# A change to a kernel

A Trainium2 kernel in raw Bass. Each change is traced through the code before it is run; then its result is given, and at the end why.

## The inputs

From the reference program:

~~~python
D_MODEL = 1024
BATCH = 1
SEQ = 2048
DEPTH = 1
N_META = 16
RWKV_WIDTH = D_MODEL // 2
HEAD_DIM = 64
RWKV_HEADS = RWKV_WIDTH // HEAD_DIM
W_LORA = 64
A_LORA = 64
G_LORA = 128
RWKV_PROJ = 3 * RWKV_WIDTH + W_LORA + A_LORA + G_LORA
RWKV_SPLITS = [RWKV_WIDTH, 2 * RWKV_WIDTH, 3 * RWKV_WIDTH, 3 * RWKV_WIDTH + W_LORA, 3 * RWKV_WIDTH + W_LORA + A_LORA]
GN_EPS = 64e-5
S5_WIDTH = D_MODEL // 2
S5_GROUP = 16
S5_GROUPS = S5_WIDTH // S5_GROUP
S5_STATE = 64
N_BRANCH = 2
PROJ_WIDTH = RWKV_PROJ + S5_WIDTH + N_BRANCH * D_MODEL
D_FF = 2816
CONV_W = 3
RMS_EPS = 1e-6
kernel_name = "rwkv7_s5_gated_hybrid_block"
~~~

The reference program's inputs, by name, type and shape:

~~~text
x: float32 [1, 2048, 1024]
meta_tokens: float32 [16, 1024]
norm_mix_pre: float32 [1, 1024]
norm_mix_post: float32 [1, 1024]
w_in: float32 [1, 1024, 4352]
rwkv_shift_mu: float32 [1, 1792]
rwkv_w0: float32 [1, 512]
rwkv_w_up: float32 [1, 64, 512]
rwkv_a0: float32 [1, 512]
rwkv_a_up: float32 [1, 64, 512]
rwkv_g_up: float32 [1, 128, 512]
rwkv_k_k: float32 [1, 512]
rwkv_k_a: float32 [1, 512]
rwkv_r_k: float32 [1, 8, 64]
rwkv_ln_gain: float32 [1, 512]
rwkv_ln_bias: float32 [1, 512]
rwkv_w_branch: float32 [1, 512, 1024]
s5_lambda_re: float32 [1, 32, 64]
s5_lambda_im: float32 [1, 32, 64]
s5_log_dt: float32 [1, 32]
s5_b_re: float32 [1, 32, 64, 16]
s5_b_im: float32 [1, 32, 64, 16]
s5_c_re: float32 [1, 32, 16, 64]
s5_c_im: float32 [1, 32, 16, 64]
s5_d: float32 [1, 512]
s5_w_glu: float32 [1, 512, 2048]
w_out: float32 [1, 1024, 1024]
norm_ffn_pre: float32 [1, 1024]
norm_ffn_post: float32 [1, 1024]
ffn_w_up: float32 [1, 1024, 5632]
ffn_conv_w: float32 [1, 3, 2816]
ffn_conv_b: float32 [1, 2816]
ffn_w_down: float32 [1, 2816, 1024]
~~~

## The kernel

This version passes the check below. Parts that the changes do not touch are left out, as marked.

~~~python
import math
from contextlib import ExitStack
import concourse.bass as bass
from concourse import mybir
F32 = mybir.dt.float32
F32R = mybir.dt.float32r
BF16 = mybir.dt.bfloat16
ALU = mybir.AluOpType
ACT = mybir.ActivationFunctionType
P = 128
D_MODEL, SEQ, N_META = 1024, 2048, 16
T = N_META + SEQ
KD = D_MODEL // P
SLOTS = 2
# ... lines 15 to 32 left out
M_FF = D_FF // P
# ... lines 34 to 49 left out
def norm_transpose(nc, name, sems, psum, src, gain_rows, x_hi, x_lo, ident):
    ROWS, UNITS, TURNS = 4, 3, 4
    TILES = [(t, t * P, min(P, T - t * P)) for t in range(-(-T // P))]
    rows_loaded, gain_loaded, squares_done, std_ready, rstd_ready, unit_ready, turned, hi_ready, lo_ready, eps_ready = sems(
        name, [("rows_loaded", ROWS), "gain_loaded", "squares_done", "std_ready", "rstd_ready", "unit_ready", "turned",
               "hi_ready", "lo_ready", "eps_ready"])
    with ExitStack() as ctx:
        sb = lambda n, shape, dt: ctx.enter_context(nc.sbuf_tensor(f"{name}_{n}", shape, dt))
        rows = sb("rows", [P, ROWS, D_MODEL], F32)
        unit = sb("unit", [P, UNITS, D_MODEL], F32)
        gains = sb("gains", [P, D_MODEL], F32)
# ... lines 61 to 97 left out
        def _(dve):
# ... lines 99 to 109 left out
            def low(t, at, n):
                dve.wait_ge(hi_ready, t + 1)
                nc.vector.tensor_tensor(x_lo[:, :, at:at + n], turned_ps(t, n), x_hi[:, :, at:at + n].bitcast(F32), ALU.subtract).then_inc(lo_ready, 1)
# ... lines 113 to 133 left out
def in_projection(nc, name, sems, psum, x_hi, x_lo, w_tiles, mu, s5_small, s5_bc, s5_tab, s5_u, s5_y, rwkv_out, gate_out, ident):
    (weight_loaded, split_hi, split_lo, products_done, evacuated, difference_ready, mixed_ready, stored, pad_ready, s5_stored) = sems(name, [
        "weight_loaded", "split_hi", "split_lo", "products_done", "evacuated", "difference_ready", "mixed_ready",
        ("stored", 2), "pad_ready", ("s5_stored", 2)])
    (small_loaded, act_small, small_ready, setup_own, setup_done, toep_zeroed, bc_loaded, b_products, b_ready, out_products, out_built,
     in_products, in_built, cs_products, cs_built, rho_copied, kernel_done, kernel_copied, skip_made, kernel_ready, e_turned, e_ready, tab_stored) = sems(name + "_tab", [
# ... lines 140 to 142 left out
    (tab_loaded, u_loaded, starts_cleared, injected, driven, inject_used, summed, scanned, state_ready, y_done, y_ready, y_stored) = sems(name + "_scan", [
# ... lines 144 to 151 left out
    with ExitStack() as ctx:
        sb = lambda n, shape, dt=F32: ctx.enter_context(nc.sbuf_tensor(f"{name}_{n}", shape, dt))
        weight = sb("weight", [P, KD, P])
        w_hi = sb("w_hi", [P, SLOTS, KD, P], F32R)
        w_lo = sb("w_lo", [P, SLOTS, KD, P], F32R)
# ... lines 157 to 191 left out
        TILES = M_S5 + M_RWKV + M_GATE
        LAST = TILES // 2 - 1
# ... lines 194 to 199 left out
        def tile_loop(eng, body, after_rwkv=None):
# ... lines 201 to 220 left out
        def _(sp):
            def load(m):
# ... lines 223 to 225 left out
                sp.dma_start(weight[:], w_tiles[bass.ds(m, 1)].rearrange("o p k c -> p (o k) c")).then_inc(weight_loaded, 16)
# ... lines 227 to 232 left out
            def store_rwkv(m, v):
                sp.wait_ge(mixed_ready, m + 1 + SLOTS - FIRST_RWKV)
                sp.dma_start(rwkv_out[bass.ds(m - FIRST_RWKV, 1)].rearrange("o p t -> p (o t)"), mixed[:, v, :]).then_inc(stored[v], 16)
            def store_gate(m, v):
                sp.wait_ge(evacuated, m * N_BLOCKS + 2 * N_BLOCKS)
                sp.dma_start(gate_out[bass.ds(m - FIRST_GATE, 1)].rearrange("o p t -> p (o t)"), mixed[:, v, :]).then_inc(stored[v], 16)
# ... lines 239 to 262 left out
            for v in range(SLOTS):
                sp.sem_inc(stored[v], 16)
# ... lines 265 to 298 left out
            for v in range(SLOTS):
                sp.wait_ge(stored[v], 16 * (M_RWKV + M_GATE) // 2 + 16)
# ... lines 301 to 357 left out
        def _(act):
# ... lines 359 to 361 left out
            def split(m, v):
                if isinstance(m, int) and m >= TILES:
                    return
                act.wait_ge(weight_loaded, 16 * m + 16)
                act.wait_ge(products_done, (m + 1) * N_BLOCKS)
                nc.scalar.activation(w_hi[:, v], weight[:], ACT.Copy).then_inc(split_hi, 1)
# ... lines 368 to 376 left out
            def tables(k):
# ... lines 378 to 380 left out
                nc.scalar.activation(in_table, psum[:, 5, :].rearrange("p (g c) -> p g c", g=TWO), ACT.Copy).then_inc(e_ready, 1)
# ... lines 382 to 385 left out
            def tile(m, i, v, kind):
# ... lines 387 to 396 left out
                else:
                    act.wait_ge(stored[v], 16 * (i - S5_END) + 16)
                for n in range(N_BLOCKS):
                    act.wait_ge(products_done, (m + SLOTS) * N_BLOCKS + n + 1)
                    done = psum[:, bank(v, n), 0:N_TOK]
                    if kind == "s5":
                        by_place = mixed[:, v, :].rearrange("p (a c) -> p c a", a=S5_CHUNK)[:, n * N_CHUNKS:(n + 1) * N_CHUNKS, :]
                        nc.scalar.activation(by_place, done.rearrange("p (c a) -> p c a", a=S5_CHUNK), ACT.Copy).then_inc(evacuated, 1)
                    elif kind == "rwkv":
                        nc.scalar.activation(pre[:, 2 + n * N_TOK:2 + (n + 1) * N_TOK], done, ACT.Copy).then_inc(evacuated, 1)
# ... lines 407 to 418 left out
        def _(dve):
# ... lines 420 to 424 left out
            def split(m, v):
# ... lines 426 to 428 left out
                V.tensor_tensor(w_lo[:, v], weight[:], w_hi[:, v].bitcast(F32), ALU.subtract).then_inc(split_lo, 1)
# ... lines 430 to 618 left out
            def tile(m, i, v, kind):
# ... lines 620 to 626 left out
                if kind == "rwkv":
# ... lines 628 to 630 left out
                    dve.wait_ge(stored[v], 16 * (i - S5_END) + 16)
                    V.tensor_tensor(mixed[:, v, :], pre[:, 1:1 + T], pre[:, 2:2 + T], ALU.subtract).then_inc(difference_ready, 1)
# ... lines 633 to 645 left out
def rwkv_prepare(nc, name, sems, psum, proj, lora, cols, prep, bonus_out, gate_out, chunk_decay):
    (loaded, ups_loaded, low_loaded, lora_ready, constants_ready, zeroed, ones_ready,
# ... lines 648 to 650 left out
     shifted, role_a, kk_a, role_b, rk_ready, bonus_ready, roles_stored, bonus_stored, gate_stored) = sems(name, [
# ... lines 652 to 665 left out
    with ExitStack() as ctx:
        sb = lambda n, shape, dt=F32: ctx.enter_context(nc.sbuf_tensor(f"{name}_{n}", shape, dt))
# ... lines 668 to 678 left out
        def units(first=0, last=UNITS):
# ... lines 680 to 753 left out
        def _(act):
# ... lines 755 to 760 left out
            def first_steps(s, j, h, n):
# ... lines 762 to 778 left out
                A.activation(blocks(gate[:, h, 0:n]), banks_of("g", n), ACT.Copy).then_inc(gate_ready, 1)
# ... lines 780 to 788 left out
            for s, j, h, n in units():
# ... lines 790 to 796 left out
                A.activation(chunk_decay[:, j, c0:c0 + (CHUNKS - FIRST if h else FIRST)], sig[:, slot, ends], ACT.Copy).then_inc(chunk_copied, 1)
# ... lines 798 to 805 left out
        def _(dve):
# ... lines 807 to 813 left out
            V.memset(mask[:, N_META:T:CHUNK], 0.0).then_inc(constants_ready, 1)
# ... lines 815 to 830 left out
            for s, j, h, n in units():
# ... lines 832 to 857 left out
                first = N_META if h == 0 else 0
                V.tensor_scalar(role_of(ROLE_A)[:, first:n:CHUNK], kk_[:, first:n:CHUNK], -1.0, None, ALU.mult).then_inc(role_a, 1)
# ... lines 860 to 863 left out
def rwkv_chunks(nc, name, sems, psum, prep, v_dram, chunk_decay, masks_dram, bonus_dram, gate_dram, cols, y_hi, y_lo, ident):
    NC_, S = CHUNKS, CHUNK
    LANES, HALF = 2, S // 2
    GROUPS = (NC_ + 1) // LANES
    WIDE = LANES * S
    (masks_loaded, pre_loaded, a_loaded, r_loaded, cleared, main_cleared, late_cleared, eps_set, unit_begun, load_begun, hold_begun) = sems(name, [
        "masks_loaded", "pre_loaded", "a_loaded", "r_loaded", "cleared", "main_cleared", "late_cleared", "eps_set", "unit_begun", "load_begun", "hold_begun"])
    (grams_done, masked, q_init, toks_done, toks_ready, x1_turned, x1_ready, lx_done, q_ready, xq_done, x_ready, xt_turned, xt_ready, held) = sems(name + "_pre", [
        ("grams_done", LANES), ("masked", LANES), ("q_init", LANES), ("toks_done", LANES), ("toks_ready", LANES), ("x1_turned", LANES), ("x1_ready", LANES),
        ("lx_done", LANES), ("q_ready", LANES), ("xq_done", LANES), ("x_ready", LANES), ("xt_turned", LANES), ("xt_ready", LANES), ("held", LANES)])
    (w_values, w_done, w_ready, u_done, u_ready, m_done, m_half, m_ready, y_state, y_done, y_ready, norm_own, sq_ready, std_done, normed, y_turned, y_flat,
     post_loaded, affine_ready, shifted, scaled, hi_ready, lo_ready) = sems(name + "_main", [
        "w_values", "w_done", "w_ready", "u_done", "u_ready", "m_done", "m_half", "m_ready", "y_state", "y_done", "y_ready", "norm_own", "sq_ready", "std_done", "normed",
        "y_turned", "y_flat", "post_loaded", "affine_ready", "shifted", "scaled", "hi_ready", "lo_ready"])
    with ExitStack() as ctx:
        sb = lambda n, shape, dt=F32: ctx.enter_context(nc.sbuf_tensor(f"{name}_{n}", shape, dt))
# ... lines 880 to 917 left out
        split = lambda t: t.rearrange("p (b i) c -> p b (i c)", b=2)
        YT_BANKS, WUM_BANKS = 4, 6
        def unit(first, place=0):
# ... lines 921 to 925 left out
        def at(eng, sem, per, c, n):
            eng.wait_ge(sem, per * c + n)
        def done(eng, sem, per, c):
            if not isinstance(c, int) or c > 0:
                eng.wait_ge(sem, per * c)
# ... lines 931 to 947 left out
        def _(sp):
# ... lines 949 to 970 left out
            def loads_of(g):
# ... lines 972 to 993 left out
                sp.wait_ge(scaled, g - 1)
# ... lines 995 to 1017 left out
            for g in (GROUPS - 2, GROUPS - 1):
                sp.wait_ge(scaled, g)
                load_post(g)
        @block.tensor
        def _(pe):
# ... lines 1023 to 1033 left out
            def products(first, layout, parts, quads=ALL, place=0, across=False, begins=True, ends=True):
                for quad in quads:
                    for p, (in_layout, weights, moving) in enumerate(parts):
                        for b, i, h in QUADS[quad]:
# ... lines 1038 to 1040 left out
                            rows, k = part_of(in_layout, i, h), index_of(in_layout, b, i, h)
# ... lines 1042 to 1158 left out
            def step(g, mains, pres):
# ... lines 1160 to 1248 left out
        def _(dve):
# ... lines 1250 to 1268 left out
            def products(n, lanes, l, last=LEVELS - 1):
                for lane in lanes:
                    at(dve, lx_done[lane], LEVELS, seen(n, lane), l + 1)
                    part = across(lane_unit(lane))[:, :, :, 0:HALF]
                    mask = pairs_of(masks[:, LEVEL + l, 0:HALF].unsqueeze(1).broadcast_to([P, PAIRS, HALF]))
                    if l < last:
                        V.tensor_tensor(pairs_of(q[:, lane]), part, mask, ALU.mult).then_inc(q_ready[lane], 1)
                    else:
                        V.tensor_tensor(even(q_last[:, last_of(lane, l)], l), by_block(part, l), by_block(mask, l), ALU.mult).then_inc(q_ready[lane], 1)
            def updates(n, lanes, l, last=LEVELS - 1):
                for lane in lanes:
# ... lines 1280 to 1283 left out
                    else:
                        done(dve, u_done, 1, u_before(n, lane))
                        V.tensor_tensor(split(x_held[:, lane]), split(x_t[:, lane]), lane_unit(lane), ALU.add).then_inc(x_ready[lane], 1)
# ... lines 1287 to 1294 left out
            def norm_mean(c):
# ... lines 1296 to 1300 left out
                V.tensor_tensor(y[:], y[:], wide_stat(0), ALU.subtract).then_inc(norm_own, 1)
# ... lines 1302 to 1310 left out
            def step(g, mains, pres):
                n = g + 1
                has_a = 0 in mains
                a, b = chunk_of(g, 0), chunk_of(g, 1)
                has_pb = not isinstance(g, int) or g >= 1
                if not pres:
                    state(a, 1)
                    for c in (b - 2, a, b):
                        norm_mean(c)
                        norm_squares(c)
                        norm_divide(c)
                    return
                if has_pb:
                    norm_mean(b - 2)
                masks_of(n, 0)
                first_x(n, 0)
                masks_of(n, 1)
                first_x(n, 1)
                if has_a:
                    state(a, 1)
                products(n, (0,), 0)
                if has_pb:
                    norm_squares(b - 2)
                products(n, (1,), 0)
                for l in range(LEVELS):
                    if l > 0:
                        products(n, pres, l)
                    if l == LEVELS - 1 and has_a:
                        norm_divide(a)
                    updates(n, pres, l)
                    if l == 0 and has_pb:
                        norm_divide(b - 2)
                    if l == 1 and has_a:
                        norm_mean(a)
                    if l == 2 and has_a:
                        norm_squares(a)
                    if l == 3:
                        state(b, 0)
# ... lines 1349 to 1358 left out
        def _(act):
# ... lines 1360 to 1364 left out
            def toks_out(n, lane):
# ... lines 1366 to 1368 left out
                A.activation(toks[:, lane].rearrange("p r (b i) c -> p b r (i c)", b=2),
                             psum[:, YT_BANKS:YT_BANKS + 2, :].rearrange("p b (r x) -> p b r x", r=4), ACT.Copy).then_inc(toks_ready[lane], 1)
            def x1_out(n, lane):
                at(act, x1_turned[lane], 1, seen(n, lane), 1)
                A.activation(split(x_t[:, lane]), lane_unit(lane), ACT.Copy).then_inc(x1_ready[lane], 1)
            def turned_x(n, lanes, l):
                for lane in lanes:
                    at(act, xt_turned[lane], LEVELS - 1, seen(n, lane), l + 1)
                    A.activation(split(x_t[:, lane]), lane_unit(lane), ACT.Copy).then_inc(xt_ready[lane], 1)
            def w_out(c):
                at(act, w_done, 1, c, 1)
                done(act, u_done, 1, c)
                A.activation(pairs_of(w[:]), across(unit(WUM_BANKS)), ACT.Copy).then_inc(w_ready, 1)
            def u_out(c):
                at(act, u_done, 1, c, 1)
                done(act, y_done, 1, c)
                A.activation(pairs_of(u[:]), across(unit(WUM_BANKS)), ACT.Copy).then_inc(u_ready, 1)
            def y_out_of(c):
                at(act, y_done, 1, c, 1)
                done(act, normed, 1, c)
                A.activation(pairs_of(y[:]), across(unit(YT_BANKS)), ACT.Copy).then_inc(y_ready, 1)
# ... lines 1390 to 1395 left out
            def y_flat_out(g, parity, lane):
                at(act, y_turned, 1, chunk_of(g, lane), 2)
                act.wait_ge(lo_ready, g + 1)
                A.activation(flat[:, parity, :, lane * S:(lane + 1) * S].rearrange("p (b i) c -> p b i c", b=2),
                             unit(YT_BANKS).rearrange("p b (i c) -> p b i c", i=2), ACT.Copy).then_inc(y_flat, 1)
# ... lines 1401 to 1404 left out
            def high_part(g, parity):
                act.wait_ge(scaled, g + 1)
                A.activation(y_hi[:, :, bass.ds(g * WIDE, WIDE)], flat[:, parity], ACT.Copy).then_inc(hi_ready, 1)
            def step(g, parity, mains, pres):
# ... lines 1409 to 1475 left out
        def _(pool):
# ... lines 1477 to 1493 left out
            def gained(g, parity):
# ... lines 1495 to 1500 left out
                G.tensor_tensor(y_g, y_g, post[:, 0], ALU.mult).then_inc(scaled, 1)
                pool.wait_ge(hi_ready, g + 1)
                G.tensor_tensor(y_lo[:, :, at_cols], y_g, y_hi[:, :, at_cols].bitcast(F32), ALU.subtract).then_inc(lo_ready, 1)
            def step(g, parity, mains, pres):
                if pres:
                    hold(g + 1, 0)
                if not isinstance(g, int) or g >= 1:
                    gained(g - 1, 1 - parity)
                if pres:
                    hold(g + 1, 1)
                else:
                    gained(g, parity)
            hold(0, 1)
            pairs_of_groups(pool, step)
def branch_mix(nc, name, sems, psum, ya_hi, ya_lo, a_first, yb_dram, w_tiles, gates, mix_out):
    act_loaded, act_split_hi, act_split_lo, weight_loaded, split_hi, split_lo, a_done, glu_done, a_mixed, sig_ready, za_used, \
        term_ready, mixed_ready, gate_a_loaded, gate_b_loaded, stored = sems(name, [
            ("act_loaded", 2), "act_split_hi", "act_split_lo", "weight_loaded", "split_hi", "split_lo", "a_done", "glu_done", "a_mixed", "sig_ready", "za_used",
            "term_ready", "mixed_ready", "gate_a_loaded", ("gate_b_loaded", 2), ("stored", 2)])
    with ExitStack() as ctx:
        sb = lambda n, shape, dt: ctx.enter_context(nc.sbuf_tensor(f"{name}_{n}", shape, dt))
# ... lines 1522 to 1524 left out
        w_hi = sb("w_hi", [P, SLOTS, 3, K4, P], F32R)
        w_lo = sb("w_lo", [P, SLOTS, 3, K4, P], F32R)
# ... lines 1527 to 1533 left out
        LAST = KD // 2 - 1
        HALF = N_BLOCKS // 2
        place_first = lambda x: x.rearrange("p (a c) -> p a c", a=S5_CHUNK)
        by_place = lambda y, k, n: y[:, k, n * N_TOK:(n + 1) * N_TOK].rearrange("p (c a) -> p a c", a=S5_CHUNK)
        def tile_loop(eng, body, first=0):
            with eng.Fori(first, LAST) as i:
                for u in range(SLOTS):
                    body(2 * i + u, i, u)
            for u in range(SLOTS):
                body(2 * LAST + u, LAST, u)
# ... lines 1544 to 1549 left out
        def _(sp):
            for u in range(SLOTS):
                sp.sem_inc(stored[u], 16)
# ... lines 1553 to 1563 left out
            def load_weights(m):
                sp.wait_ge(split_lo, m)
                sp.dma_start(weight[:], w_tiles[bass.ds(m, 1)].rearrange("o p a k c -> p (o a k) c")).then_inc(weight_loaded, 16)
            def store(m, u):
                sp.wait_ge(mixed_ready, m * N_BLOCKS + 2 * N_BLOCKS)
                sp.dma_start(mix_out[bass.ds(m, 1)].rearrange("o p t -> p (o t)"), mixed[:, u, :]).then_inc(stored[u], 16)
            sp.dma_start(weight[:], w_tiles[0:1].rearrange("o p a k c -> p (o a k) c")).then_inc(weight_loaded, 16)
# ... lines 1571 to 1576 left out
            load_weights(1)
            for n in range(3, N_BLOCKS):
                load_activations(n)
            with sp.Fori(0, LAST) as i:
                for u in range(SLOTS):
                    m = 2 * i + u
                    load_gate_a(m + 1)
                    load_weights(m + 2)
# ... lines 1585 to 1592 left out
            for u in range(SLOTS):
                sp.wait_ge(stored[u], 16 * KD // 2 + 16)
        @block.tensor
        def _(pe):
            pe.sem_inc(a_done, SLOTS * N_BLOCKS)
            pe.sem_inc(glu_done, 2 * SLOTS * N_BLOCKS)
            def product(out, u, part, w_y):
                for k in range(K4):
                    for q, (w, y) in enumerate(w_y(k)):
                        mm = nc.tensor.matmul(out, w[:, u, part, k, :], y, start=(k == 0 and q == 0), stop=(k == K4 - 1 and q == 2))
                return mm
            def tile(m, i, u):
                pe.wait_ge(split_hi, m + 1)
                pe.wait_ge(split_lo, m + 1)
                for n in range(N_BLOCKS):
                    pe.wait_ge(a_mixed, m * N_BLOCKS + n + N_BLOCKS - A_BANKS + 1)
                    cols = slice(a_first + n * N_TOK, a_first + (n + 1) * N_TOK)
                    product(psum[:, a_bank(n), 0:N_TOK], u, 0,
                            lambda k: ((w_hi, ya_hi[:, k, cols]), (w_hi, ya_lo[:, k, cols]), (w_lo, ya_hi[:, k, cols]))).then_inc(a_done, 1)
                for n in range(N_BLOCKS):
                    cols = slice(n * N_TOK, (n + 1) * N_TOK)
                    pe.wait_ge(act_split_lo, (n + 1) * K4)
                    for j in range(2):
# ... lines 1616 to 1619 left out
                        product(psum[:, glu_bank(n, j), 0:N_TOK], u, 2 - j,
                                lambda k: ((w_hi, y_hi[:, k, cols]), (w_hi, y_lo[:, k, cols]), (w_lo, y_hi[:, k, cols]))).then_inc(glu_done, 1)
            tile_loop(pe, tile)
        @block.scalar
        def _(act):
            act.sem_inc(sig_ready, 3)
            def split(m, u):
                if isinstance(m, int) and m >= KD:
                    return
                act.wait_ge(weight_loaded, 16 * m + 16)
                act.wait_ge(glu_done, (m + 1) * 2 * N_BLOCKS)
                nc.scalar.activation(w_hi[:, u], weight[:], ACT.Copy).then_inc(split_hi, 1)
            split(0, 0)
            def split_activations(n):
                act.wait_ge(act_loaded[n % 2], 16 * (n // 2) + 16)
                for k in range(K4):
                    nc.scalar.activation(by_place(y_hi, k, n), place_first(raw[n % 2][:, k, :]), ACT.Copy).then_inc(act_split_hi, 1)
            def tile(m, i, u):
# ... lines 1638 to 1640 left out
                split(m + 1, 1 - u)
# ... lines 1642 to 1651 left out
        def _(dve):
# ... lines 1653 to 1655 left out
            def split(m, u):
# ... lines 1657 to 1659 left out
                nc.vector.tensor_tensor(w_lo[:, u], weight[:], w_hi[:, u].bitcast(F32), ALU.subtract).then_inc(split_lo, 1)
            split(0, 0)
            def split_activations(n):
                for k in range(K4):
                    dve.wait_ge(act_split_hi, n * K4 + k + 1)
                    nc.vector.tensor_tensor(by_place(y_lo, k, n), place_first(raw[n % 2][:, k, :]), by_place(y_hi, k, n).bitcast(F32), ALU.subtract).then_inc(act_split_lo, 1)
            def tile(m, i, u):
                dve.wait_ge(stored[u], 16 * i + 16)
# ... lines 1668 to 1674 left out
                split(m + 1, 1 - u)
# ... lines 1676 to 1681 left out
                    dve.wait_ge(glu_done, ((m + SLOTS) * N_BLOCKS + n) * 2 + 2)
                    dve.wait_ge(sig_ready, q + 1 + 3)
                    nc.vector.tensor_tensor(term[:, n % 2, :], psum[:, glu_bank(n, 1), 0:N_TOK], sig[:, n % 2, :], ALU.mult).then_inc(za_used, 1)
                    dve.wait_ge(za_used, q + 1 + 3)
                    nc.vector.tensor_tensor(term[:, n % 2, :], term[:, n % 2, :], gate[:, 1, cols], ALU.mult).then_inc(term_ready, 1)
                    dve.wait_ge(term_ready, q + 1)
                    dve.wait_ge(a_mixed, (m + 2) * N_BLOCKS)
                    nc.vector.tensor_tensor(mixed[:, u, cols], mixed[:, u, cols], term[:, n % 2, :], ALU.add).then_inc(mixed_ready, 1)
            for u in range(SLOTS):
                tile(u, 0, u)
            tile_loop(dve, tile, 1)
def token_projection(nc, name, sems, psum, acts, first_col, w_dram, k_tiles, passes, gain, residual, out, out_first, meta_tile, next_norm=None):
    TILES = SEQ // P
# ... lines 1695 to 1706 stand in the diff
        sb = lambda n, shape, dt: ctx.enter_context(nc.sbuf_tensor(f"{name}_{n}", shape, dt))
        w_hi = sb("w_hi", [P, k_tiles, D_MODEL], F32R)
        w_lo = sb("w_lo", [P, k_tiles, D_MODEL], F32R)
        w_raw = sb("w_raw", [P, RAW, D_MODEL], F32)
        a_raw = sb("a_raw", [P, k_tiles, P], F32)
        a_hi = sb("a_hi", [P, SLOTS, k_tiles, P], F32R)
        a_lo = sb("a_lo", [P, SLOTS, k_tiles, P], F32R)
        rows = sb("rows", [P, SLOTS, D_MODEL], F32)
        squares = sb("squares", [P, D_MODEL], BF16)
        stat = sb("stat", [P, SLOTS, 3], F32)
        eps = sb("eps", [P, 1], F32)
        gains = sb("gains", [P, D_MODEL], F32)
        sums = sb("sums", [P, TILES if passes > 1 else SLOTS, D_MODEL], F32)
        if next_norm:
            next_x, next_gain, ident = next_norm
# ... lines 1722 to 1729 stand in the diff
                    return (part * TILES + TILES, TILES, 0, TILES // 2, N_META, -N_META) if meta_tile and r == TILES else None
                return (r + part * TILES, r, u, i, P, r * P)
            def step(i, u):
                after = args(i + u, 1 - u)
                if ahead and after:
                    ahead(*after)
                if body:
                    body(*args(i, u))
            for i in range(first):
                step(i, 0)
                step(i, 1)
            with eng.Fori(first, LAST) as i:
# ... lines 1742 to 1748 stand in the diff
            return ap.rearrange("p a b -> p (a b)")
        @block.sync
        def _(sp):
            for u in range(SLOTS):
                sp.sem_inc(stored[u], 16)
            def load_acts(part, r, n, token):
                sp.wait_ge(acts_lo, r + (part * TILES + 1))
                src = acts[part * k_tiles:(part + 1) * k_tiles, :, bass.ds(token + first_col, n)]
                sp.dma_start(a_raw[:, :, 0:n], src.rearrange("k p t -> p k t")).then_inc(acts_loaded, 16)
            def load_rows(r, u, n, token):
                sp.wait_ge(finished, r + 1)
                sp.dma_start(rows[0:n, u, :], residual[bass.ds(token + N_META, n), :]).then_inc(rows_loaded[u], 16)
            def store(r, u, n, token):
# ... lines 1762 to 1784 stand in the diff
                    r = 2 * i + u
                    load_acts(part, r, P, r * P)
# ... lines 1787 to 1793 stand in the diff
            if meta_tile:
                store(TILES, 0, N_META, -N_META)
            for u in range(SLOTS):
                sp.wait_ge(stored[u], 16 * (TILES // 2 + 1 + (meta_tile and u == 0)))
        @block.tensor
        def _(pe):
            pe.sem_inc(k_done, k_tiles)
            for part in range(passes):
                def products(s, r, u, i, n, token):
                    pe.wait_ge(acts_hi, s + 1)
                    pe.wait_ge(acts_lo, s + 2)
                    pe.wait_ge(evacuated, s + 1)
                    for k in range(k_tiles):
                        pe.wait_ge(w_lo_done, part * k_tiles + k + 1)
                        for h in range(2):
                            for a, w in ((a_hi, w_hi), (a_hi, w_lo), (a_lo, w_hi)):
                                mm = nc.tensor.matmul(psum[0:n, 2 * u + h, :], a[:, u, k, 0:n], w[:, k, h * HALF:(h + 1) * HALF],
                                                      start=(k == 0 and a is a_hi and w is w_hi), stop=(k == k_tiles - 1 and a is a_lo))
                        mm.then_inc(k_done, 1)
                def turn(s, r, u, i, n, token):
                    pe.wait_ge(row_normed, r + 1 + SLOTS)
                    pe.wait_ge(turned_out, r + 1)
                    for k in range(KD):
                        mm = nc.tensor.transpose(psum[:, 4 + 2 * u + k // 4, k % 4 * P:k % 4 * P + n], row_normed_buf[0:n, u, k * P:(k + 1) * P], ident[0:n, 0:n])
                    mm.then_inc(turned, 1)
                if next_norm:
                    pe.sem_inc(turned, SLOTS)
                    products(0, 0, 0, 0, P, 0)
                    tiles(pe, products, turn, part)
                else:
                    tiles(pe, None, products, part)
        @block.scalar
        def _(act):
            nc.scalar.preload_act_table(ACT.Sqrt)
            act.sem_inc(squares_done, 1)
            act.sem_inc(row_squares_done, 1)
# ... lines 1830 to 1838 stand in the diff
                        act.wait_ge(k_done, (s + 2) * k_tiles)
                        nc.scalar.activation(flat(sums[:, bass.ds(r, 1), :]), banks, ACT.Copy).then_inc(evacuated, 1)
                        return
                    if passes > 1:
                        act.wait_ge(summed, r + 1)
                        total = flat(sums[:, bass.ds(r, 1), :])
                    else:
                        act.wait_ge(k_done, (s + 2) * k_tiles)
                        total = banks
                    act.wait_ge(scaled, r + 1)
                    act.wait_ge(squares_done, r + 1)
                    nc.scalar.activation(squares[0:n, :], total, ACT.Square, accum_out=stat[0:n, u, 0:1]).then_inc(squares_done, 1)
                    act.wait_ge(squares_done, r + 2)
                    nc.scalar.activation(stat[0:n, u, 1:2], stat[0:n, u, 0:1], ACT.Sqrt, scale=1.0 / D_MODEL, bias=eps[0:n]).then_inc(std_ready, 1)
                    if next_norm:
                        act.wait_ge(finished, r + (1 + SLOTS))
                        act.wait_ge(row_normed, r + 1)
                        act.wait_ge(row_squares_done, r + 1)
                        nc.scalar.activation(row_squares[0:n, :], sums[0:n, u, :], ACT.Square, accum_out=row_stat[0:n, u, 0:1]).then_inc(row_squares_done, 1)
                        act.wait_ge(row_squares_done, r + 2)
                        nc.scalar.activation(row_stat[0:n, u, 1:2], row_stat[0:n, u, 0:1], ACT.Sqrt, scale=1.0 / D_MODEL, bias=eps[0:n]).then_inc(row_std_ready, 1)
# ... lines 1860 to 1870 stand in the diff
            dve.sem_inc(acts_lo, 1)
            dve.sem_inc(evacuated, SLOTS)
            dve.sem_inc(scaled, SLOTS)
            dve.sem_inc(finished, SLOTS)
            dve.sem_inc(row_normed, SLOTS)
            dve.sem_inc(turned_out, SLOTS)
# ... lines 1877 to 1883 stand in the diff
                        total = source = flat(sums[:, bass.ds(r, 1), :])
                        dve.wait_ge(k_done, (s + 2) * k_tiles)
                        nc.vector.tensor_tensor(total, total, banks, ALU.add).then_inc(summed, 1)
                        dve.wait_ge(summed, r + 1)
                        dve.sem_inc(evacuated, 1)
                    else:
                        total, source = sums[0:n, u, :], banks
                        dve.wait_ge(stored[u], 16 * i + 16)
                    dve.wait_ge(std_ready, r + 1)
                    nc.vector.reciprocal(stat[0:n, u, 2:3], stat[0:n, u, 1:2]).then_inc(rstd_ready, 1)
                    dve.wait_ge(rstd_ready, r + 1)
                    nc.vector.scalar_tensor_tensor(total, source, stat[0:n, u, 2:3], gains[0:n, :], ALU.mult, ALU.mult).then_inc(scaled, 1)
                    dve.wait_ge(scaled, r + (1 + SLOTS))
                    if passes == 1:
                        dve.sem_inc(evacuated, 1)
                    dve.wait_ge(rows_loaded[u], 16 * i + 16)
                    nc.vector.tensor_tensor(total, total, rows[0:n, u, :], ALU.add).then_inc(finished, 1)
                    if next_norm:
                        dve.wait_ge(row_std_ready, r + 1)
                        nc.vector.reciprocal(row_stat[0:n, u, 2:3], row_stat[0:n, u, 1:2]).then_inc(row_rstd_ready, 1)
                        dve.wait_ge(row_rstd_ready, r + 1)
                        dve.wait_ge(finished, r + (1 + SLOTS))
                        dve.wait_ge(turned, r + 1)
                        nc.vector.tensor_scalar(row_normed_buf[0:n, u, :], total, row_stat[0:n, u, 2:3], None, ALU.mult).then_inc(row_normed, 1)
                        if not isinstance(r, int) or r > 0:
                            channels_out(r - 1, 1 - u, P, (token - P) if n == P else SEQ - P)
                def channels_out(r, u, n, token):
                    dve.wait_ge(turned, r + 1 + SLOTS)
                    banks = psum[:, 4 + 2 * u:6 + 2 * u, :].rearrange("p b (k t) -> p b k t", t=P)[:, :, :, 0:n]
                    nc.vector.tensor_tensor(next_x[:, :, bass.ds(token + N_META, n)].rearrange("p (b k) t -> p b k t", b=2), banks,
                                            next_gain.rearrange("p (b k) -> p b k", b=2).unsqueeze(3).broadcast_to([P, 2, 4, n]), ALU.mult).then_inc(turned_out, 1)
                split(part * TILES, 0, 0, 0, P, 0)
# ... lines 1916 to 1922 stand in the diff
                if next_norm:
                    channels_out(TILES, 0, N_META, -N_META)
def ffn_up(nc, name, sems, psum, x, x_hi, x_lo, w_tiles, conv_w, conv_b, hidden_out):
    weight_loaded, split_hi, split_lo, products_done, a_evacuated, conv_done, gelu_done, b_used, tap_done, stored = sems(name, [
        "weight_loaded", "split_hi", "split_lo", "products_done", "a_evacuated", "conv_done", "gelu_done", "b_used", "tap_done", ("stored", 2)])
    x_split_hi, x_split_lo = sems(name + "_x", ["x_split_hi", "x_split_lo"])
    with ExitStack() as ctx:
        sb = lambda n, shape, dt: ctx.enter_context(nc.sbuf_tensor(f"{name}_{n}", shape, dt))
        weight = sb("weight", [P, 2, KD, P], F32)
        w_hi = sb("w_hi", [P, SLOTS, 2, KD, P], F32R)
        w_lo = sb("w_lo", [P, SLOTS, 2, KD, P], F32R)
        a_pre = sb("a_pre", [P, T], F32)
        hidden = sb("hidden", [P, SLOTS, SEQ], F32)
        block = ctx.enter_context(nc.Block())
        GROUPS = 2 * N_BLOCKS
        LAST = M_FF // 2 - 1
        def tile_loop(eng, body):
            with eng.Fori(0, LAST) as i:
                for u in range(SLOTS):
                    body(2 * i + u, i, u)
            for u in range(SLOTS):
                body(2 * LAST + u, LAST, u)
        block_cols = lambda n: slice(n * N_TOK, (n + 1) * N_TOK)
        def bank(u, part, n):
            return (u * GROUPS + part * N_BLOCKS + n) % 8
        @block.sync
        def _(sp):
            def load(m):
                sp.wait_ge(split_lo, m + 1)
                sp.dma_start(weight[:], w_tiles[bass.ds(m, 1)].rearrange("o p a k c -> p (o a k) c")).then_inc(weight_loaded, 16)
            def store(m, u):
                sp.wait_ge(b_used, m * N_BLOCKS + 2 * N_BLOCKS)
                sp.dma_start(hidden_out[bass.ds(m, 1)].rearrange("o p t -> p (o t)"), hidden[:, u, :]).then_inc(stored[u], 16)
            for u in range(SLOTS):
                sp.sem_inc(stored[u], 16)
            for u in range(SLOTS):
                load(u)
            with sp.Fori(1, M_FF // 2) as i:
# ... lines 1961 to 1963 left out
            for u in range(SLOTS):
                store(2 * LAST + u, u)
            for u in range(SLOTS):
                sp.wait_ge(stored[u], 16 * M_FF // 2 + 16)
        @block.tensor
        def _(pe):
            pe.sem_inc(products_done, SLOTS * GROUPS)
            def tile(m, i, u):
                pe.wait_ge(split_hi, m + 1)
                pe.wait_ge(split_lo, m + 2)
                for part in range(2):
                    for n in range(N_BLOCKS):
                        before = part * N_BLOCKS + n - 8
# ... lines 1977 to 1985 left out
                        for k in range(KD):
                            for w, y in ((w_hi, x_hi), (w_hi, x_lo), (w_lo, x_hi)):
                                mm = nc.tensor.matmul(psum[:, bank(u, part, n), 0:N_TOK], w[:, u, part, k, :],
                                                      y[:, k, block_cols(n)],
                                                      start=(k == 0 and w is w_hi and y is x_hi), stop=(k == KD - 1 and w is w_lo))
# ... lines 1991 to 1993 left out
        def _(act):
            act.sem_inc(a_evacuated, N_BLOCKS)
            def split(m, i, u):
                if isinstance(i, int) and i > LAST:
                    return
                act.wait_ge(weight_loaded, 16 * m + 16)
                act.wait_ge(products_done, (m + 1) * GROUPS)
                nc.scalar.activation(w_hi[:, u], weight[:], ACT.Copy).then_inc(split_hi, 1)
            def split_x(n):
                nc.scalar.activation(x_hi[:, :, block_cols(n)], x[:, :, block_cols(n)], ACT.Copy).then_inc(x_split_hi, 1)
            for n in range(N_BLOCKS):
                if n == N_BLOCKS // 2:
                    split(0, 0, 0)
                split_x(n)
            def tile(m, i, u):
                split(m + 1, i + u, 1 - u)
                act.wait_ge(conv_done, m + 1)
                for n in range(N_BLOCKS):
                    act.wait_ge(products_done, (m + SLOTS) * GROUPS + n + 1)
                    nc.scalar.activation(a_pre[:, n * N_TOK:(n + 1) * N_TOK], psum[:, bank(u, 0, n), 0:N_TOK], ACT.Copy).then_inc(a_evacuated, 1)
# ... lines 2014 to 2017 left out
        def _(dve):
# ... lines 2019 to 2021 left out
            def split(m, i, u):
                if isinstance(i, int) and i > LAST:
                    return
                dve.wait_ge(split_hi, m + 1)
                nc.vector.tensor_tensor(w_lo[:, u], weight[:], w_hi[:, u].bitcast(F32), ALU.subtract).then_inc(split_lo, 1)
            def split_x(n):
                dve.wait_ge(x_split_hi, n + 1)
                nc.vector.tensor_tensor(x_lo[:, :, block_cols(n)], x[:, :, block_cols(n)], x_hi[:, :, block_cols(n)].bitcast(F32), ALU.subtract).then_inc(x_split_lo, 1)
            for n in range(N_BLOCKS):
                if n == N_BLOCKS // 2:
                    split(0, 0, 0)
                split_x(n)
            def tile(m, i, u):
                split(m + 1, i + u, 1 - u)
                dve.wait_ge(a_evacuated, (m + 2) * N_BLOCKS)
                dve.wait_ge(stored[u], 16 * i + 16)
                out = hidden[:, u, :]
                tap = lambda j: a_pre[:, N_META - 2 + j:N_META - 2 + j + SEQ]
# ... lines 2040 to 2046 left out
                for n in range(N_BLOCKS):
                    skip = N_META if n == 0 else 0
                    cols = hidden[:, u, n * N_TOK - N_META + skip:(n + 1) * N_TOK - N_META]
# ... lines 2050 to 2052 left out
def hybrid_block(nc, ins, out):
# ... lines 2054 to 2065 left out
    with ExitStack() as ctx:
        in_use = []
        def sems(prefix, names):
            def new(n):
                in_use.append(nc.alloc_semaphore(f"{prefix}_{n}"))
                return in_use[-1]
            return [new(n) if isinstance(n, str) else [new(f"{n[0]}{j}") for j in range(n[1])] for n in names]
# ... lines 2073 to 2081 left out
        consts_loaded, = sems("main", ["consts_loaded"])
# ... lines 2083 to 2090 left out
        with ExitStack() as inner:
            x_hi, x_lo = normed_part("x_hi", inner), normed_part("x_lo", inner)
            norm_transpose(nc, "pre", sems, psum, ins["h0"], ins["mix_pre"], x_hi, x_lo, ident)
            in_projection(nc, "proj", sems, psum, x_hi, x_lo, ins["w_in_tiles"], cols[:, COL["mu"]:COL["mu"] + M_RWKV],
                          ins["s5_small"], ins["s5_bc"], s5_tab, s5_u, s5_y, rwkv_proj, gates, ident)
        stage_ends()
        rwkv_prepare(nc, "prep", sems, psum, rwkv_proj, ins["lora"], cols, roles, bonus, rwkv_gate, decay)
        with ExitStack() as inner:
            before = 2 * CHUNK - N_META
            y_hi, y_lo = (inner.enter_context(nc.sbuf_tensor(n, [P, PAIRS, before + T], F32R)) for n in ("rwkv_y_hi", "rwkv_y_lo"))
            rwkv_chunks(nc, "chunk", sems, psum, roles, rwkv_proj[2 * PAIRS:3 * PAIRS], decay, ins["chunk_masks"], bonus, rwkv_gate, cols, y_hi, y_lo, ident)
            stage_ends()
            branch_mix(nc, "mix", sems, psum, y_hi, y_lo, before, s5_y, ins["w_mix_tiles"], gates, mixed)
        with ExitStack() as inner:
            h_normed = inner.enter_context(nc.sbuf_tensor("h_normed", [P, KD, T], F32))[:]
            token_projection(nc, "mixout", sems, psum, mixed, N_META, ins["w_out"], KD, 1, ins["mix_post"], ins["h0"], h1, N_META, True,
                             (h_normed, cols[:, COL["ffn_pre"]:COL["ffn_pre"] + KD], ident))
            stage_ends()
        with ExitStack() as inner:
            h_lo, h_hi = normed_part("h_lo", inner), normed_part("h_hi", inner)
            ffn_up(nc, "up", sems, psum, h_normed, h_hi, h_lo, ins["w_up_tiles"], cols[:, COL["conv_w"]:COL["conv_w"] + CONV_W * M_FF],
                   cols[:, COL["conv_b"]:COL["conv_b"] + M_FF], hidden)
        token_projection(nc, "down", sems, psum, hidden, 0, ins["w_down"], M_FF // 2, 2, ins["ffn_post"], h1, out, 0, False)
        stage_ends()
def lay_out(np, i):
# ... lines 2116 to 2118 left out
    def k_tiles(w, width):
# ... lines 2120 to 2129 left out
    rows = lambda a: np.broadcast_to(a[None], (P, *a.shape))
# ... lines 2131 to 2167 left out
~~~

## The check

Each version is built for the chip and then run in the instruction-level simulator with its race detector on. The run must end, and the outputs must be finite and agree with the reference within bounds. A version can fail by a data race, a semaphore race, a deadlock, NaN or inf, wrong values, a read of memory that it has not written, or a refusal by the build. The simulator fills memory that was never written with NaN and refuses most reads of bytes that still belong to an earlier tile.

## Change 1, to the kernel above

~~~diff
--- before.py
+++ after.py
@@ -1695,12 +1695,13 @@
     LAST = TILES // 2 - 1
     HALF = D_MODEL // 2
     RAW = 3
-    assert passes <= 2 and not ((meta_tile or next_norm) and passes > 1)
+    NEXT_RAW = RAW + SLOTS + 1
+    assert passes <= 2 and not ((meta_tile or next_norm) and passes > 1) and (next_norm or passes > 1)
     weight_loaded, w_hi_done, w_lo_done, k_done, acts_loaded, acts_hi, acts_lo, evacuated, rows_loaded, summed, \
-        squares_done, std_ready, rstd_ready, scaled, finished, stored, gain_loaded, eps_ready = sems(name, [
-            ("weight_loaded", RAW), "w_hi_done", "w_lo_done", "k_done", "acts_loaded", "acts_hi", "acts_lo",
+        squares_done, std_ready, rstd_ready, scaled, finished, stored, gain_loaded, eps_ready, meta_loaded = sems(name, [
+            ("weight_loaded", k_tiles), "w_hi_done", "w_lo_done", "k_done", "acts_loaded", "acts_hi", "acts_lo",
             "evacuated", ("rows_loaded", 2), "summed", "squares_done", "std_ready", "rstd_ready", "scaled", "finished",
-            ("stored", 2), "gain_loaded", "eps_ready"])
+            ("stored", 2), "gain_loaded", "eps_ready", "meta_loaded"])
     row_squares_done, row_std_ready, row_rstd_ready, row_normed, turned, turned_out = sems(name + "_next", [
         "row_squares_done", "row_std_ready", "row_rstd_ready", "row_normed", "turned", "turned_out"])
     with ExitStack() as ctx:
@@ -1722,8 +1723,19 @@
             row_normed_buf = sb("row_normed_buf", [P, SLOTS, D_MODEL], F32)
             row_squares = sb("row_squares", [P, D_MODEL], BF16)
             row_stat = sb("row_stat", [P, SLOTS, 3], F32)
+        if meta_tile:
+            a_meta = sb("a_meta", [P, k_tiles, N_META], F32)
         block = ctx.enter_context(nc.Block())
-        def tiles(eng, ahead, body, part, first=0):
+        def raw_of(part, k):
+            if part:
+                spare = [rows[:, u, :] for u in range(SLOTS)] + [gains[:]]
+                return w_raw[:, k % NEXT_RAW, :] if k % NEXT_RAW < RAW else spare[k % NEXT_RAW - RAW]
+            if passes > 1:
+                spare = [sums[:, TILES - 1 - j, :] for j in range(k_tiles - RAW)]
+            else:
+                spare = [sums[:, u, :] for u in range(SLOTS)] + [row_normed_buf[:, u, :] for u in range(SLOTS)] + [rows[:, SLOTS - 1, :]]
+            return w_raw[:, k, :] if k < RAW else spare[k - RAW]
+        def tiles(eng, ahead, body, part, first=0, with_last=True):
             def args(i, u):
                 r = 2 * i + u
                 if isinstance(r, int) and r >= TILES:
@@ -1742,7 +1754,8 @@
                 step(i, 0)
                 step(i, 1)
             step(LAST, 0)
-            step(LAST, 1)
+            if with_last:
+                step(LAST, 1)
             if meta_tile and body:
                 body(*args(LAST + 1, 0))
         def flat(ap):
@@ -1762,23 +1775,29 @@
                 sp.wait_ge(finished, r + (1 + SLOTS))
                 total = flat(sums[:, bass.ds(r, 1), :]) if passes > 1 else sums[0:n, u, :]
                 sp.dma_start(out[bass.ds(token + out_first, n), :], total).then_inc(stored[u], 16)
-            def load_weights(first, last):
-                for q in range(first, last):
-                    if q >= RAW:
-                        sp.wait_ge(w_lo_done, q - RAW + 1)
-                    sp.dma_start(w_raw[:, q % RAW, :], w_dram[q]).then_inc(weight_loaded[q % RAW], 16)
+            def load_weights(part, first, last):
+                for k in range(first, last):
+                    if part and k < RAW:
+                        sp.wait_ge(w_lo_done, k + 1)
+                    if part and k >= NEXT_RAW:
+                        sp.wait_ge(w_lo_done, k_tiles + k - NEXT_RAW + 1)
+                    sp.dma_start(raw_of(part, k), w_dram[part * k_tiles + k]).then_inc(weight_loaded[k], 16)
             load_acts(0, 0, P, 0)
-            load_weights(0, k_tiles)
-            sp.dma_start(gains[:], gain).then_inc(gain_loaded, 16)
+            load_weights(0, 0, k_tiles)
+            part = passes - 1
             if passes > 1:
-                load_weights(k_tiles, k_tiles + RAW)
-                with sp.Fori(1, TILES) as r:
+                load_acts(0, 1, P, P)
+                load_weights(1, 0, NEXT_RAW)
+                with sp.Fori(2, TILES) as r:
                     load_acts(0, r, P, r * P)
                 load_acts(1, 0, P, 0)
-                load_weights(k_tiles + RAW, 2 * k_tiles)
-            part = passes - 1
+                load_weights(1, NEXT_RAW, k_tiles)
+            if meta_tile:
+                sp.dma_start(a_meta[:], acts[0:k_tiles, :, first_col - N_META:first_col].rearrange("k p t -> p k t")).then_inc(meta_loaded, 16)
+            load_acts(part, 1, P, P)
+            sp.wait_ge(w_lo_done, passes * k_tiles)
+            sp.dma_start(gains[:], gain).then_inc(gain_loaded, 16)
             load_rows(0, 0, P, 0)
-            load_acts(part, 1, P, P)
             load_rows(1, 1, P, P)
             with sp.Fori(1, TILES // 2) as i:
                 for u in range(SLOTS):
@@ -1787,7 +1806,6 @@
                     load_rows(r, u, P, r * P)
                     store(r - 2, u, P, (r - 2) * P)
             if meta_tile:
-                load_acts(part, TILES, N_META, -N_META)
                 load_rows(TILES, 0, N_META, -N_META)
             for u in range(SLOTS):
                 store(TILES - 2 + u, u, P, (TILES - 2 + u) * P)
@@ -1830,9 +1848,12 @@
             act.wait_ge(eps_ready, 1)
             for part in range(passes):
                 def split(s, r, u, i, n, token):
-                    act.wait_ge(acts_loaded, 16 * s + 16)
+                    if n == P:
+                        act.wait_ge(acts_loaded, 16 * s + 16)
+                    else:
+                        act.wait_ge(meta_loaded, 16)
                     act.wait_ge(k_done, s * k_tiles if not isinstance(s, int) or s > 1 else k_tiles)
-                    nc.scalar.activation(a_hi[:, u, :, 0:n], a_raw[:, :, 0:n], ACT.Copy).then_inc(acts_hi, 1)
+                    nc.scalar.activation(a_hi[:, u, :, 0:n], (a_raw if n == P else a_meta)[:, :, 0:n], ACT.Copy).then_inc(acts_hi, 1)
                 def finish(s, r, u, i, n, token):
                     banks = flat(psum[0:n, 2 * u:2 * u + 2, :])
                     if part < passes - 1:
@@ -1860,11 +1881,14 @@
                 split(part * TILES, 0, 0, 0, P, 0)
                 for k in range(k_tiles):
                     q = part * k_tiles + k
-                    act.wait_ge(weight_loaded[q % RAW], 16 * (q // RAW) + 16)
+                    act.wait_ge(weight_loaded[k], 16 * part + 16)
                     if part:
                         act.wait_ge(k_done, TILES * k_tiles + k + 1)
-                    nc.scalar.activation(w_hi[:, k, :], w_raw[:, q % RAW, :], ACT.Copy).then_inc(w_hi_done, 1)
-                tiles(act, split, finish, part)
+                    nc.scalar.activation(w_hi[:, k, :], raw_of(part, k), ACT.Copy).then_inc(w_hi_done, 1)
+                if part:
+                    held_finish(TILES - 1, TILES - 1, 1, LAST, P, (TILES - 1) * P)
+                tiles(act, split, finish, part, with_last=part == passes - 1)
+                held_finish = finish
         @block.vector
         def _(dve):
             nc.vector.memset(eps[:], RMS_EPS).then_inc(eps_ready, 1)
@@ -1877,7 +1901,7 @@
             for part in range(passes):
                 def split(s, r, u, i, n, token):
                     dve.wait_ge(acts_hi, s + 1)
-                    nc.vector.tensor_tensor(a_lo[:, u, :, 0:n], a_raw[:, :, 0:n], a_hi[:, u, :, 0:n].bitcast(F32), ALU.subtract).then_inc(acts_lo, 1)
+                    nc.vector.tensor_tensor(a_lo[:, u, :, 0:n], (a_raw if n == P else a_meta)[:, :, 0:n], a_hi[:, u, :, 0:n].bitcast(F32), ALU.subtract).then_inc(acts_lo, 1)
                 def finish(s, r, u, i, n, token):
                     banks = flat(psum[0:n, 2 * u:2 * u + 2, :])
                     if passes > 1:
@@ -1916,7 +1940,7 @@
                 for k in range(k_tiles):
                     q = part * k_tiles + k
                     dve.wait_ge(w_hi_done, q + 1)
-                    nc.vector.tensor_tensor(w_lo[:, k, :], w_raw[:, q % RAW, :], w_hi[:, k, :].bitcast(F32), ALU.subtract).then_inc(w_lo_done, 1)
+                    nc.vector.tensor_tensor(w_lo[:, k, :], raw_of(part, k), w_hi[:, k, :].bitcast(F32), ALU.subtract).then_inc(w_lo_done, 1)
                 if part == passes - 1:
                     dve.wait_ge(gain_loaded, 16)
                 tiles(dve, split, finish if part == passes - 1 else None, part, 1 if next_norm else 0)
~~~

### Trace

1. The hunks in order.
- Hunk 1: `NEXT_RAW` = 3+2+1 = 6, a new assert, `weight_loaded` grows from 3 to `k_tiles` semaphores, and `meta_loaded` is added.
- Hunk 2: `a_meta` [128, k_tiles, 16]; `raw_of(part, k)` borrows `sums`, `row_normed_buf`, `rows` and `gains` as weight staging; `tiles` gains `with_last`.
- Hunk 3: `step(LAST, 1)` becomes optional.
- Hunk 4: the SP queue's load order, with `gains` moved behind `w_lo_done`.
- Hunk 5: the meta `load_acts` goes.
- Hunk 6: the ACT split reads `a_meta` for n = 16.
- Hunk 7: ACT waits `weight_loaded[k]`, reads `raw_of`, calls `held_finish` in part 1, and passes `with_last=part == passes - 1`.
- Hunks 8 and 9: DVE reads `a_meta` and `raw_of`.

2. Assert and shapes. "mixout" has passes 1, k_tiles 8, `next_norm` set and `meta_tile` true. "down" has passes 2, k_tiles 11 and neither. Both satisfy the assert. In "mixout" the spare list has 2+2+1 = 5 entries for k = 3..7. In "down", part 0 has 8 entries for k = 3..10, namely `sums` 15 down to 8. `a_meta` costs 8·16·4 = 512 bytes per partition, a small growth. `weight_loaded` adds at most 8 semaphores.

3. "mixout" staging. Does anything write `sums[:, 0]` or `row_normed_buf` while it holds weights? DVE writes them in `finish`, which follows its own `w_lo` loop in program order and waits `std_ready`. That chain goes back through `k_done` to PE, and PE waits `pe.wait_ge(w_lo_done, part * k_tiles + k + 1)`. `rows[:, 1]` is reloaded only after `sp.wait_ge(w_lo_done, passes * k_tiles)` = 8, so all eight stagings have been read by then.

4. "mixout" gains. DVE waits `gain_loaded` only after its eight `w_lo` writes, and SP waits for those same eight. Nothing circular arises. `load_acts(part, 1, ...)` waits `acts_lo` ≥ 2, which is the initial 1 plus split(0), and DVE makes split(0) before the weights.

5. "mixout" meta tile. `first_col` is 16, so the source columns are 0:16, the same as the old token −16 plus 16. ACT waits `meta_loaded` 16, and one DMA gives 16. Ordinary loads number 2 + 14 = 16 and the ordinary splits are s = 0..15, so the last threshold of 256 matches. DVE reads `a_meta` behind `acts_hi` s+1. This call is sound by the printed lines.

6. "down", SP, part 0. `load_acts(0,0)`; eleven weight loads into distinct places; `load_acts(0,1)` at `acts_lo` ≥ 2; then part 1's k = 0, 1, 2 wait `w_lo_done` 1, 2, 3, and k = 3, 4, 5 go to `rows` 0, `rows` 1 and `gains`, which are idle in part 0. The loop r = 2..15 waits `acts_lo` 3..16. `load_acts(1,0)` waits 17 = 1 + 16 splits. For k = 6..10, SP waits `w_lo_done` 12..16, that is, the reader of slot k−6. The order on these stagings holds.

7. Does ACT's part 0 write to `sums[8]` to `sums[15]` overtake the staged weights? Its wait is `k_done` ≥ (s+2)·11. Even s = 0 needs tile 0 complete, hence all eleven `w_lo_done`. It does not overtake them.

8. ACT, part 0, in "down". `tiles(act, split, finish, 0, with_last=False)` runs finishes 0..14; split(15) is issued in `step(LAST, 0)`, and `step(LAST, 1)` would have had `args(8, 0)` = None for `ahead`. So only finish(15) is withheld. PE tile 15 needs `evacuated` ≥ 16, and it holds 2 + 15 = 17. `k_done` reaches 11 + 176 = 187.

9. ACT, part 1. split(16) waits `acts_loaded` 272 and `k_done` ≥ 176, both reached. The weight loop waits `weight_loaded[k]` ≥ 32 and `k_done` ≥ 176+k+1, at most 187, also reached. All eleven `w_hi` are made and DVE follows with `w_lo`, which brings `w_lo_done` to 22.

10. Then comes `held_finish(TILES - 1, TILES - 1, 1, LAST, P, ...)`. Which branch does it take? The function was made in part 0's trip by `def finish(s, r, u, i, n, token):`, and its body tests `if part < passes - 1:`. `part` is no parameter and no default; it is the loop variable of the enclosing `_`, shared by every closure made there. At the time of the call the loop has moved on and `part` is 1. The test is 1 < 1, false. The copy of the banks to `sums[15]` with its `evacuated` increment is therefore not emitted. Since `passes > 1`, the emitted code starts with `act.wait_ge(summed, r + 1)`, that is, `summed` ≥ 16.

11. Can `summed` reach 16? Only DVE's part 1 `finish` increments it, once per tile; DVE's printed initial increments name `acts_lo`, `evacuated`, `scaled`, `finished`, `row_normed` and `turned_out`, not `summed`. DVE passes `gain_loaded`, since SP has seen `w_lo_done` 22. It then enters `tiles` with first = 0, and `step` calls `ahead` before `body`. The first is split with s = 17: `dve.wait_ge(acts_hi, s + 1)` = 18. ACT has made 17 `acts_hi` increments (s = 0..16); the 18th lies in ACT's `tiles` call, after `held_finish`. So DVE waits for ACT at 18 with `summed` = 0, and ACT waits for DVE at `summed` 16.

12. Can another engine break this? PE tile 16 needs `acts_hi` 17, `acts_lo` 18 (1 + 17) and `evacuated` 17, which is exactly 2 + 15, so it runs and brings `k_done` to 198. It may overwrite nothing of tile 15, since u = 0 uses banks 0 and 1. PE tile 17 needs `acts_hi` 18 and stops. SP's `load_acts(1, 1)` needs `acts_lo` 18, which is reached; it then goes on to wait for later splits and finishes. None of them increments `summed` or `acts_hi`.

13. Weighing. The staging reuse, the meta path and the counts close. The late-bound `part` is certain on every schedule: in "down", ACT emits the final-pass finish in place of the held evacuation and blocks at `summed` ≥ 16. The missing sum for tile 15 would also have given wrong numbers, but no output stage gets that far. The forecast is a deadlock of ACT and DVE, with PE and SP stopped behind them.

Verdict before the run: it deadlocks (chance of passing: 3 in 100).

### Result

The version failed with a semaphore race.

~~~text
SemaphoreRace: SP (I-12345) increments semaphore 116:down_weight_loaded3 from 16 to 32 and is not ordered after Activation (I-13159)'s wait for it >= 16, which can be met by SP (I-12329) (incremented it to 16) and also by this update: on hardware the wait may pass after either.
~~~

## Trying a fix

In "down", `weight_loaded[3]` gets 16 from part 0's load and 32 from part 1's. SP issues the second behind `if part and k < RAW:`, which guards only k = 0, 1, 2, so SP has seen `w_lo_done` 3. That orders neither ACT's wait for `weight_loaded[3]` ≥ 16 nor part 0's DMA before the new increment. Idle `rows` protects bytes, not the count; k = 4, 5 slip alike. A repair must order each reload behind its part 0 use: `w_lo_done` k + 1 follows `w_hi_done` k + 1 and ACT's wait. From k = 6 the waits, 12 upward, suffice. Steps 10 to 12 also hold: `held_finish` reads `part` as 1 and waits `summed` 16. It needs part 0's value, bound at definition.

~~~diff
--- before.py
+++ after.py
@@ -1778,5 +1778,5 @@
             def load_weights(part, first, last):
                 for k in range(first, last):
-                    if part and k < RAW:
+                    if part and k < NEXT_RAW:
                         sp.wait_ge(w_lo_done, k + 1)
                     if part and k >= NEXT_RAW:
@@ -1855,5 +1855,5 @@
                     act.wait_ge(k_done, s * k_tiles if not isinstance(s, int) or s > 1 else k_tiles)
                     nc.scalar.activation(a_hi[:, u, :, 0:n], (a_raw if n == P else a_meta)[:, :, 0:n], ACT.Copy).then_inc(acts_hi, 1)
-                def finish(s, r, u, i, n, token):
+                def finish(s, r, u, i, n, token, part=part):
                     banks = flat(psum[0:n, 2 * u:2 * u + 2, :])
                     if part < passes - 1:
~~~

SP now waits `w_lo_done` 1 to 6 before the six reloads; all eleven part 0 loads are already issued, so DVE reaches those counts without SP. The held finish waits `k_done` 187, exactly 11 + 176, copies tile 15 and brings `evacuated` to 18 for PE tile 17. ACT then makes split 17, which releases DVE. DVE's own `evacuated` increments follow that split. The remaining risk is an ordering in left-out lines or a further hidden race around the held copy. Chance of passing: 88 in 100.

The patched version passed the check.

The pass confirms the two hunks together, though not on a chip; neither was tested alone. They cure both faults. "A repair must order each reload behind its part 0 use" is too strict for k = 3, 4, 5, whose new places are idle: a semaphore of its own for each of those reloads would need no such order, and with the shared semaphore it would be enough that SP waits for `weight_loaded[k]` ≥ 16 first. For k = 0, 1, 2 the bytes of `w_raw` need the order as well. The new waits hold k = 3, 4, 5 until `w_lo_done` 4, 5, 6, and `w_hi_done` k + 1 would already order the count. The borrowed staging and the held finish stay.

## Why change 1 failed

The deciding rule is for a wait for at least a count: an increment it did not count, but which could meet it in place of one that it did, is safe only when ordered after the wait, or after the increments that it did count. The Trainium skill's DMA page backs it for the chip: two DMAs in flight on one semaphore can reach 16 between them before the first has fully landed, so ACT could split stale bytes. The fault could therefore give wrong values on a chip, but no version was run there. Before change 1, `sp.wait_ge(w_lo_done, q - RAW + 1)` ordered each reuse.

The second fault goes by Python's closure rule: a loop variable read in a function body has its value at the call, while a default argument keeps the value it had at the definition.

The trace in hindsight. Step 6 failed. It noted that k = 3, 4, 5 "go to `rows` 0, `rows` 1 and `gains`, which are idle in part 0" and closed with "The order on these stagings holds". It tested bytes only and did not ask about the load's semaphore. Step 9 quoted `weight_loaded[k]` ≥ 32 without asking whether the second increment could arrive before part 0's wait for 16. The unguarded range between `k < RAW` and `k >= NEXT_RAW`, beside `.then_inc(weight_loaded[k], 16)`, showed it before the run.

Steps 10 to 12 name a second fault, and their deciding counts recheck: `acts_hi` 17 against 18, `summed` 0 against 16. That deadlock was never seen in a run: the first run ended on the race, and the patched version binds `part` as a default. Step 13 called the deadlock certain and made it the forecast without knowing of the race in the weight loads. Its "The staging reuse, the meta path and the counts close" repeats step 6's omission.

To carry over. When a change sends later loads to fresh buffers and drops their waits, check the completion semaphore apart from the buffer: each reuse that the consumer's wait for the previous load does not count must be ordered after that wait, or after the increments which that wait counts.
